# A change to a kernel

A Trainium2 kernel in Tile. Each change is traced through the code before it is run; then its result is given, and at the end why.

## The inputs

From the reference program:

~~~python
D_MODEL = 1024
BATCH = 1
SEQ = 1024
DEPTH = 2
N_MIXERS = 2
N_MLA_LAYERS = (DEPTH + 1) // 2
N_DIL_LAYERS = DEPTH // 2
MLA_HEADS = 16
MLA_NOPE = 64
MLA_ROPE = 32
MLA_QK = MLA_NOPE + MLA_ROPE
MLA_V = 64
Q_LORA = 3 * D_MODEL // 8
KV_LORA = D_MODEL // 4
MLA_IN = Q_LORA + KV_LORA + MLA_ROPE
ROPE_THETA = 10000.0
Q_BLOCK = 128
DIL_GROUPS = ((128, 1), (512, 4), (2048, 16))
N_DIL_GROUPS = len(DIL_GROUPS)
DIL_HEADS = 16
DIL_HEAD_DIM = 64
DIL_IN = N_DIL_GROUPS * 3 * DIL_HEADS * DIL_HEAD_DIM
N_BUCKETS = 32
MAX_DISTANCE = 1024
D_FF = 4 * D_MODEL
N_MOD = 6
EPS = 1e-6
kernel_name = "hybrid_mla_dilated_encoder"
_drawn_inputs = setup_inputs
def setup_inputs(seed: int = 0) -> dict:
    key = jax.random.key(seed)
    ks = jax.random.split(key, 24)
    f32 = jnp.float32
    nrm = lambda k, shape, s: jax.random.normal(k, shape, f32) * s
    gain = lambda k, shape: 1.0 + 0.05 * jax.random.normal(k, shape, f32)
    D = D_MODEL
    return {
        "x": nrm(ks[0], (BATCH, SEQ, D), 1.0),
        "c": nrm(ks[1], (BATCH, D), 1.0),
        "positions": jnp.broadcast_to(jnp.arange(SEQ, dtype=jnp.int32), (BATCH, SEQ)),
        "ada_w": nrm(ks[2], (DEPTH, D, N_MOD * D), 0.5 * D ** -0.5),
        "ada_b": nrm(ks[3], (DEPTH, N_MOD * D), 0.02),
        "norm_mix": gain(ks[4], (DEPTH, D)),
        "norm_mlp": gain(ks[5], (DEPTH, D)),
        "mlp_w1": nrm(ks[6], (DEPTH, D, D_FF), D ** -0.5),
        "mlp_w2": nrm(ks[7], (DEPTH, D_FF, D), D_FF ** -0.5),
        "mla_w_in": nrm(ks[8], (N_MLA_LAYERS, D, MLA_IN), D ** -0.5),
        "mla_g_qa": gain(ks[9], (N_MLA_LAYERS, Q_LORA)),
        "mla_w_qb": nrm(ks[10], (N_MLA_LAYERS, Q_LORA, MLA_HEADS * MLA_QK), Q_LORA ** -0.5),
        "mla_g_kva": gain(ks[11], (N_MLA_LAYERS, KV_LORA)),
        "mla_w_kvb": nrm(ks[12], (N_MLA_LAYERS, KV_LORA, MLA_HEADS * (MLA_NOPE + MLA_V)), KV_LORA ** -0.5),
        "mla_g_q": gain(ks[13], (N_MLA_LAYERS, MLA_QK)),
        "mla_g_k": gain(ks[14], (N_MLA_LAYERS, MLA_QK)),
        "mla_w_o": nrm(ks[15], (N_MLA_LAYERS, MLA_HEADS * MLA_V, D), (MLA_HEADS * MLA_V) ** -0.5),
        "dil_w_in": nrm(ks[16], (N_DIL_LAYERS, D, DIL_IN), D ** -0.5),
        "dil_g_q": gain(ks[17], (N_DIL_LAYERS, N_DIL_GROUPS, DIL_HEAD_DIM)),
        "dil_g_k": gain(ks[18], (N_DIL_LAYERS, N_DIL_GROUPS, DIL_HEAD_DIM)),
        "dil_w_o": nrm(ks[19], (N_DIL_LAYERS, DIL_HEADS * DIL_HEAD_DIM, D), (DIL_HEADS * DIL_HEAD_DIM) ** -0.5),
        "rel_bias": nrm(ks[20], (N_BUCKETS, N_DIL_GROUPS * DIL_HEADS), 0.3),
    }
def setup_inputs(seed=0):
    import zlib
    import numpy as np
    out = dict(_drawn_inputs(seed))
    spreads = {}
    factors = {'norm_mix': 8.0,
     'mla_g_qa': 8.0,
     'mla_w_qb': 2.748,
     'mla_g_kva': 8.0,
     'mla_g_q': 8.0,
     'mla_g_k': 8.0,
     'dil_g_q': 8.0,
     'dil_g_k': 8.0,
     'rel_bias': 5.849}
    for name, (base, spread) in spreads.items():
        noise = np.random.default_rng([zlib.crc32(name.encode()), seed]).standard_normal(out[name].shape)
        drawn = base * np.exp(spread * noise) if base else spread * noise
        out[name] = jnp.asarray(drawn.astype(out[name].dtype))
    for name, factor in factors.items():
        out[name] = (out[name] * factor).astype(out[name].dtype)
    return out
~~~

## The kernel

This version passes the check below. Parts that the changes do not touch are left out, as marked.

~~~python
import math
from contextlib import ExitStack
from fractions import Fraction
import concourse.bass as bass
import concourse.tile as tile
from concourse import mybir
from concourse.masks import make_identity
F32 = mybir.dt.float32
F32R = mybir.dt.float32r
F16 = mybir.dt.float16
BF16 = mybir.dt.bfloat16
I32 = mybir.dt.int32
# ... lines 13 to 15 left out
PSUM = bass.MemoryType.PSUM
DRAM = bass.MemoryType.DRAM
P = 128
D = 1024
S = 1024
# ... lines 21 to 25 left out
QK = 96
# ... lines 27 to 35 left out
class K:
    def __init__(self, ctx, tc, a, ng=29):
        self.ctx, self.tc, self.nc, self.a = ctx, tc, tc.nc, a
        nc = tc.nc
        self.cp = ctx.enter_context(tc.tile_pool(name="const", bufs=1))
        self.gp = ctx.enter_context(tc.tile_pool(name="gran", bufs=ng))
        self.tp = ctx.enter_context(tc.tile_pool(name="tmp", bufs=4))
        self.sp = ctx.enter_context(tc.tile_pool(name="small", bufs=4))
        nc.vector.memset(self.sp.tile([P, 32], F32, tag="pad", bufs=1, name="pad"), 0.0)
        self.dp = ctx.enter_context(tc.tile_pool(name="scratch", bufs=1, space=DRAM))
# ... lines 46 to 48 left out
    def aux(self, n):
        self.ax = ExitStack()
        self.ap = self.ax.enter_context(self.tc.tile_pool(name=self.nm("aux"), bufs=n, reuse_waits="tile"))
    def aux_end(self):
        self.ax.close()
    def X(self, name, shape=(P, 1024), dt=F32R):
# ... lines 55 to 57 left out
    def nm(self, s):
        self.n += 1
        return f"{s}_{self.n}"
    def G(self, name, shape=(P, 1024), dt=F32R):
        return self.gp.tile(list(shape), dt, tag="g", name=self.nm(name))
    def T(self, name, shape=(P, 512), dt=F32, tag="t2"):
        return self.tp.tile(list(shape), dt, tag=tag, name=self.nm(name))
# ... lines 65 to 73 left out
        self.ident = self.C("ident", [P, P])
# ... lines 75 to 77 left out
        self.mods = {}
# ... lines 79 to 96 left out
    def split(self, hi, lo, src, lo_eng=None):
        nc = self.nc
        nc.scalar.activation(hi, src, AF.Copy)
        (lo_eng or nc.vector).tensor_tensor(lo, src, hi.bitcast(F32), op=ALU.subtract)
# ... lines 101 to 111 left out
        for r0, r1, src in ((0, 96, "ada_b"), (96, 112, "norm_mix"), (112, 128, "norm_mlp")):
            nc.gpsimd.dma_start(out=self.rows[r0:r1, :], in_=a[src].rearrange("l (r p) -> (l r) p", p=P))
        for r0, r1, src in ((0, 3, "mla_g_qa"), (3, 5, "mla_g_kva")):
            nc.gpsimd.dma_start(out=self.rows2[r0:r1, :], in_=a[src].rearrange("o (r p) -> (o r) p", p=P))
        for r, src in ((5, "mla_g_q"), (6, "mla_g_k")):
# ... lines 117 to 127 left out
        ps = psp.tile([P, 512], F32, tag="b1", name=self.nm("psc"))
# ... lines 129 to 146 left out
        ps = psp.tile([P, 512], F32, tag=tag, name=self.nm("psac"))
# ... lines 148 to 153 left out
    def pin_from(self, mark, engine=None):
        bb = self.nc.cur_bb.bb.instructions
        last = {}
        for n, i in enumerate(bb):
            prev, last[i.engine] = last.get(i.engine), i
            if n >= mark and prev is not None and engine in (None, i.engine):
                self.tc.add_manual_dep(i, prev.name, mybir.DependencyInfo(
                    mybir.DependencyClass.NoSync, mybir.DependencyReason.DATA), reason="pin_from")
# ... lines 162 to 177 left out
    def ada_end(self, l, s, acc, row, psp, tag):
        nc = self.nc
        PS = lambda: psp.tile([P, 512], F32, tag=tag, bufs={"m": 8, "t": 3}.get(tag), name=self.nm("psac"))
# ... lines 181 to 187 left out
        ps = PS()
# ... lines 189 to 191 left out
    def ada_step(self, psp, tag, ahead=1):
# ... lines 193 to 216 left out
    def gate(self, l, k, alloc=None):
        g = (alloc or self.G)("gate", dt=F32)
        self.nc.sync.dma_start(out=g, in_=self.gates[l * 2 + k : l * 2 + k + 1, :].broadcast_to([P, 1024]))
        return g
# ... lines 221 to 229 left out
    def xhat(self, xs, alloc=None, pin=False, act=False, between=None, pinv=False):
# ... lines 231 to 251 left out
        ps = psp.tile([P, 512], F32, tag=tag, bufs={"h": 2, "m": 8}.get(tag), name=self.nm("pst"))
# ... lines 253 to 255 left out
    def h_at(self):
        Hh = [[], []]
        at = lambda k, d: Hh[k][d // 2][:, d % 2, :]
        at.tiles = Hh
        return Hh, at
    def h_store(self, Hh, d, x, mods, act=False, alloc=None, pin=False, keep=None):
# ... lines 262 to 279 left out
    def h_steps(self, xs, mods, alloc=None, halloc=None, pin=False, act=False, keep=None):
        Hh, at = self.h_at()
        xh = []
        steps = [lambda psp, tag: xh.extend(self.xhat(xs, alloc, pin, act))]
# ... lines 284 to 287 left out
    def h_forms(self, xs0, xs1, mods, xalloc):
# ... lines 289 to 291 left out
        steps = [[lambda psp, tag, x=x, i=i: xh[i].append(self.xhat1(x, xalloc)) for x in v] for i, v in
                 enumerate((xs0, xs1))]
        tt = lambda o, x, y: self.pinned(nc.vector.tensor_tensor(o, x, y, op=ALU.subtract))
        def form(name, src, pin=False):
            g = [self.G("hf", (P, 2, 512)) for _ in range(2)]
            nc.scalar.activation(g[0], src, AF.Copy)
            lo = nc.vector.tensor_tensor(g[1], src, g[0].bitcast(F32), op=ALU.subtract)
# ... lines 299 to 308 left out
        def first(psp, tag, d):
# ... lines 310 to 343 left out
    def load(self, src, shape, name, dt=F32, alloc=None, pin=False):
# ... lines 345 to 349 left out
    def wsplit(self, src, shape, name, row=None, gain=None, alloc=None):
        nc = self.nc
        raw = self.load(src, shape, name + "r")
        hi, lo = ((alloc or self.G)(name + k, shape) for k in "hl")
# ... lines 354 to 396 left out
        for name, off in (("cos", 0.25), ("sin", 0.0)):
# ... lines 398 to 427 left out
        src = self.a["mla_w_in"][0, d * P : (d + 1) * P, :]
# ... lines 429 to 432 left out
    def w_in_split(self, raw):
        hi, lo = self.G("wih", (P, 672)), self.G("wil", (P, 672))
        self.pinned(self.nc.scalar.activation(hi, raw, AF.Copy))
        self.pinned(self.nc.gpsimd.tensor_tensor(lo, raw, hi.bitcast(F32), op=ALU.subtract))
        return hi, lo
    def mla(self, xs, ada0, xs1, mods, tail):
# ... lines 439 to 449 left out
        def heads_split(i, raw):
            n, alloc = (768, 768, 768, 1024, 1024)[i], self.X if i < 4 else self.G
            hi, lo = (alloc("wh" + k, (P, n)) for k in "hl")
# ... lines 453 to 456 left out
        with tc.tile_pool(name="psA", bufs=2, space=PSUM, reuse_waits="tile") as psp:
# ... lines 458 to 466 left out
            Hh, at = self.h_at()
            B1 = lambda name: psp.tile([P, 512], F32, tag="b1", name=self.nm(name))
# ... lines 469 to 473 left out
            def project(pq, pkv, h, t, d):
                tl = slice((t % 4) * P, (t % 4 + 1) * P)
                for ps, o, n in ((pq, 0, 416), (pkv, 416, 256)):
                    hh, hl, wh, wl = h(0, d)[:, tl], h(1, d)[:, tl], wi[d][0][:, o : o + n], wi[d][1][:, o : o + n]
# ... lines 478 to 558 left out
            at1, steps = self.h_steps(xs1, mods, self.X, self.X, pin=True)
# ... lines 560 to 567 left out
            w0 = []
            for t in (4, 6):
                ps = [psums(t), psums(t + 1)]
                for d in range(ND):
                    if t == 4:
                        steps.pop(0)(psp, "b1")
                    if d > (1 if t == 4 else 4) and todo:
                        tp, m = todo.pop(0)
# ... lines 576 to 593 left out
        def prep(h, part, pt):
# ... lines 595 to 605 left out
            hi, lo = hd[n + "h"][0:QK, sl], hd[n + "l"][0:QK, sl]
# ... lines 607 to 636 left out
        with tc.tile_pool(name="psB", bufs=8, space=PSUM, reuse_waits="tile") as psp:
# ... lines 638 to 703 left out
        O = [[[None] * 4 for _ in range(2)] for _ in range(2)]
        oTd = self.dp.tile([4, 2, P, 2, 512], F32, name="moTd")
        OT = {}
        with tc.tile_pool(name="psC", bufs=2, space=PSUM, reuse_waits="tile") as psp:
            PT = lambda name: psp.tile([P, 512], F32, tag="t", bufs=3, name=self.nm(name))
            ps_av, ps_p = {}, {}
            def scores(n):
                h, kt = divmod(n, 8)
                hd = heads[h]
                ps = [psp.tile([P, 512], F32, tag="s", bufs=3, name=self.nm("pss")) for _ in range(2)]
                ks = slice(kt * P, (kt + 1) * P)
                for b in range(2):
                    qs, o = slice(b * 512, (b + 1) * 512), ps[b]
                    nc.tensor.matmul(o, hd["kh"][:, ks], hd["qh"][:, qs], start=True, stop=False)
                    nc.tensor.matmul(o, hd["kh"][0:QK, ks], hd["ql"][0:QK, qs], start=False, stop=False)
                    nc.tensor.matmul(o, hd["kl"][0:QK, ks], hd["qh"][0:QK, qs], start=False, stop=True)
                    if b == 0:
                        between(n)
                return ps
# ... lines 723 to 725 left out
            def weights(n, ps):
                p, ph, pl = self.G("p", dt=F32), self.G("ph"), self.G("pl")
# ... lines 728 to 731 left out
            def av(n):
# ... lines 733 to 736 left out
                ph, pl = ps_p.pop(n)
# ... lines 738 to 777 left out
            def spread(h):
# ... lines 779 to 781 left out
                elif pr % 2 == 0:
                    for k in range(2):
                        for th in range(2):
                            O[k][th][pr // 2] = self.X(f"oT{k}", (P, 2, 512))
                for th in range(2):
                    hi, lo = (OT["s"][k][:, th, :] if pr < 4 else O[k][th][pr // 2][:, pr % 2, :] for k in range(2))
                    self.split(hi, lo, f[:, th * 512 : (th + 1) * 512], nc.gpsimd)
                if pr < 4:
                    for k, x in enumerate(OT["s"]):
# ... lines 791 to 793 left out
            mid, late, end = {}, {}, {}
            put = lambda n, f, *x, to=todo: to.setdefault(max(n, 0), []).append(lambda: f(*x))
            for h in range(1, H):
# ... lines 797 to 801 left out
                for j, m in enumerate((10, 9, 9, 8, 7, 7, 6, 5)):
                    for b in range(2):
                        put(j // 2 if h == 1 else 8 * h - m, lambda h, j, b: rowmax(h, j, b, PT("pmx")), h, j, b, to=mid)
                put(8 * h - 4, lambda h: rowstore(h, PT("pmt")), h, to=late)
            for h in range(H):
                put(8 * h + 9, evict, h, to=end)
                put(8 * h + 12, recip, h)
                put(8 * h + 14, finish, h)
                if h % 2:
                    put(8 * h + 16, spread, h, to=end)
            mark = len(nc.cur_bb.bb.instructions)
            for n in range(N + 17):
                for f in tail.pop(n, ()):
# ... lines 815 to 817 left out
                if n < N:
                    ps = scores(n)
# ... lines 820 to 825 left out
                for f in late.pop(n, ()):
# ... lines 827 to 829 left out
                for f in end.pop(n, ()):
# ... lines 831 to 833 left out
            self.pin_from(mark)
        return O, oTd
    def reload(self, O, src, pp, th, eng=None):
        for k in range(2):
            O[k][th][pp] = self.G("oT", (P, 2, 512))
            o = O[k][th][pp] if eng is None else O[k][th][pp].bitcast(F32)
            (eng or self.nc.gpsimd).dma_start(out=o, in_=src(pp, k, th))
    def wo_raw(self, w_o, b, dp):
        return self.load(w_o[dp * 256 : (dp + 1) * 256, b * 512 : (b + 1) * 512].rearrange("(d p) f -> p d f", p=P),
                         (P, 2, 512), "wor")
    def wo_form(self, raw):
        hi, lo = (self.G("wo" + k, (P, 2, 512)) for k in "hl")
        self.split(hi, lo, raw)
        return hi, lo
# ... lines 848 to 856 stand in the diff
                    d = order[i]
                    o = [O[k][t // 4][d // 2][:, d % 2, tl] for k in range(2)]
                    w = [wo[b][d // 2][k][:, d % 2, :] for k in range(2)]
                    self.mm3(ps, o[0], o[1], w[0], w[1], i == 0, i == ND - 1)
            def finish(ps, t, b):
                ks = slice(b * 512, (b + 1) * 512)
# ... lines 863 to 869 stand in the diff
            for i in range(8 + 6):
                if i < 8:
                    pss.append(Y())
                    part(pss[i], *items[i], 0, 6)
                if i >= 6:
                    part(pss[i - 6], *items[i - 6], 6, 8)
                    finish(pss[i - 6], *items[i - 6])
                    if items[i - 6][1] == 1:
                        steps.pop(0)(psp, "h")
                        done(items[i - 6][0])
            for i, (t, b) in enumerate(items):
                ps = Y()
                part(ps, t + 4, b, 0, 8)
                finish(ps, t + 4, b)
                if b == 1:
                    steps1.pop(0)(psp, "h")
                    done(t + 4)
                for _ in range((0, 2, 2, 2, 2, 0, 0, 0)[i]):
                    steps.pop(0)(psp, "h")
                for f in more.get(i, ()):
                    f()
        return at, (at1, steps1)
    def w1_half(self, l, c):
        src = self.a["mlp_w1"][l].rearrange("(d p) f -> p d f", p=P)[:, :, c * 256 : c * 256 + P]
# ... lines 894 to 898 left out
    def mlp_early(self, l, E):
        Ls, raws = [{} for _ in range(E)], {}
# ... lines 901 to 907 left out
    def mlp7(self, l, early, R, steps, xd, out, more=(), nxt=None, keep=None):
        nc, a = self.nc, self.a
        NP = FF // 256
        tt = lambda o, x, y, op=ALU.add: nc.vector.tensor_tensor(o, x, y, op=op)
        uf = self.dp.tile([7, NP, P, 512], F32, name=f"uf{l}")
        UF = {n: i for i, n in enumerate(("L11", "S1", "L12", "L22", "S3", "S2", "S4"))}
        prod = [("L11", "R11"), ("L12", "R21"), ("S4", "R22"), ("L22", "T4"), ("S1", "T1"), ("S2", "T2"), ("S3", "T3")]
        order, order2 = ([prod[i - 1] for i in o] for o in ((1, 6, 2, 7, 5, 4, 3), (1, 6, 5, 2, 3, 7, 4)))
        with self.tc.tile_pool(name="psM", bufs=8, space=PSUM, reuse_waits="tile") as psp:
# ... lines 917 to 923 left out
            def w_sums(L, q):
                S = [self.X("ws", (P, 2, 4, P), F32) for _ in range(2)]
                L.update({f"S{2 * i + j + 1}": S[i][:, j] for i in range(2) for j in range(2)})
                q = dict(q, **{n: L[n] for n in ("S1", "S2")})
                tt(q["S1"], q["L21"], q["L22"])
                tt(q["S2"], q["S1"], q["L11"], ALU.subtract)
                tt(L["S3"], q["L11"], q["L21"], ALU.subtract)
                tt(L["S4"], q["L12"], q["S2"], ALU.subtract)
# ... lines 932 to 1011 left out
            E = len(Ls)
# ... lines 1013 to 1017 left out
            at = {ci: n for n, ci in enumerate(seq)}
            N = len(seq)
            first = [min(at[(c, i)] for i in range(7) if c >= E or i not in (0, 2)) for c in range(NP)]
# ... lines 1021 to 1075 left out
            at = lambda q, t: q[t // 2][:, t % 2, :]
            xs = [None] * 8
            last = len(dsteps) - 1
            c1, c2 = slice(0, 512), slice(512, 1024)
            V, done = {}, []
# ... lines 1081 to 1102 left out
            more = list(more)
            h = None
            for n, (i, gr) in enumerate(dsteps):
# ... lines 1106 to 1136 left out
                if gr == NP // 2 - 1:
                    done = [(i, t, ps[t]) for t in range(4)]
# ... lines 1139 to 1151 left out
        ps = psp.tile([P, 512], F32, tag="b1", name=self.nm("pse"))
# ... lines 1153 to 1156 left out
        ps = psp.tile([P, 512], F32, tag="b1", name=self.nm("psp"))
# ... lines 1158 to 1167 left out
    def bias_setup(self, bp, pos):
# ... lines 1169 to 1175 left out
        parts = []
# ... lines 1177 to 1189 left out
    def bias_even(self, bp, psp, tag):
        nc = self.nc
        writes = []
        pos, bnd, parts = self.bias_setup(bp, self.G("posrow", (P, S), I32)[0:32, :])
# ... lines 1194 to 1198 left out
        late = []
        oh = self.G("oh", (P, 3, 256), BF16)
        for g, dil in enumerate((1, 4, 16)):
# ... lines 1202 to 1215 left out
        for g in range(3):
# ... lines 1217 to 1220 left out
            V = bp.tile([P, 257], F32, tag=f"bv{g}", name=self.nm("bv"))
            nc.vector.memset(V, NEG)
            lo, hi = (0, 129) if g < 2 else (1, 128)
# ... lines 1224 to 1238 left out
    def bias_any(self):
        nc, a, tc = self.nc, self.a, self.tc
        with tc.If(self.even == 0):
            with tc.tile_pool(name="gen", bufs=2) as gp, tc.tile_pool(name="gen1", bufs=1) as g1, \
                    tc.tile_pool(name="genp", bufs=3, space=PSUM) as psp:
                pos, bnd, parts = self.bias_setup(g1, g1.tile([P, S], I32, name="gpos"))
                msk = g1.tile([P, 2, 256], F32, name="msk")
                nc.sync.dma_start(out=msk, in_=a["bounds"][:, 2:514].rearrange("p (a b) -> p a b", a=2))
                for g, dil in enumerate((1, 4, 16)):
# ... lines 1248 to 1261 left out
                    for t in range(NT):
# ... lines 1263 to 1272 left out
                        for j0 in range(64, 192, 32) if g == 2 else range(0, 256, 32):
# ... lines 1274 to 1286 left out
                            X = gp.tile([P, 8, P], BF16, name=self.nm("gx"), tag="gx")
                            self.onehot(bnd, X, dl, fd, ft)
                            ps = psp.tile([P, 8, H, 4], F32, tag="b1", name=self.nm("psg"))
# ... lines 1290 to 1306 left out
    def dil_weights(self, g, pr, alloc=None):
        w_in = self.a["dil_w_in"][0]
        raws = []
# ... lines 1310 to 1316 left out
        def split():
            out = []
            for raw in raws:
                hi, lo = self.G("wqkh", (P, 4, 256)), self.G("wqkl", (P, 4, 256))
# ... lines 1321 to 1334 left out
    def dil_v(self, xs, mods, at0, keep, w11, f11, vd):
# ... lines 1336 to 1345 left out
        V = {}
        Hh, at1 = self.h_at()
# ... lines 1348 to 1368 left out
        def out(g, t, c, o, ps, op=ALU.add):
# ... lines 1370 to 1395 left out
        A, S = {}, {}
# ... lines 1397 to 1417 left out
        def h_sums(k):
# ... lines 1419 to 1423 left out
            tt(a11, S["S1"][k], a11, ALU.subtract)
            tt(a12, a12, a11, ALU.subtract)
            nc.gpsimd.dma_start(out=hd[k], in_=a21)
        with self.tc.tile_pool(name="psV", bufs=8, space=PSUM, reuse_waits="tile") as psp:
            done = None
            load(0, "21")
            load(0, "12")
            xh = self.xhat(xs, self.X, pinv=True)
            last = len(seq) - 1
            for n, (g, i) in enumerate(seq):
                if done:
                    evict(*done)
# ... lines 1436 to 1448 left out
                if n == 1:
                    for k in range(2):
                        h_sums(k)
                    for x, k in (("S2", 0), ("S4", 2)):
                        S[x] = keep[k : k + 2]
                    h_form("S2", S.pop("S2"), self.X)
                elif 1 < n < 6:
                    x = ("S1", "S3", "L22", "S4")[n - 2]
                    h_form(x, A.pop(1) if x == "L22" else S.pop(x), self.G if x == "L22" else self.X)
                ps = [psp.tile([P, 512], F32, tag="m", name=self.nm("psv")) for _ in range(4)]
# ... lines 1459 to 1466 left out
                done = n, ps
                if 3 < n < last - 2:
                    for _ in range(2):
# ... lines 1470 to 1475 left out
                elif n == last - 1:
                    for raw in raws:
                        f = [self.G("hT" + k, (P, 2, 512)) for k in "hl"]
# ... lines 1479 to 1482 left out
                    w = w()
            evict(*done)
        return at1, w
    def dil(self, at0, at1, tail, wqk, vd):
        nc, a, tc = self.nc, self.a, self.tc
# ... lines 1488 to 1496 stand in the diff
        nc.sync.dma_start(out=gk, in_=a["dil_g_k"].rearrange("o g e -> o (g e)").broadcast_to([P, 192]).rearrange("p (g e) -> p g e", g=3))
        nc.vector.scalar_tensor_tensor(gain, gain, 64 ** -0.5, gk, op0=ALU.mult, op1=ALU.mult)
        stat = dpool.tile([P, 3, 8, 2, H], F32, name="stat", bufs=1)
        Ud = self.dp.tile([8, S, 2, P], F32, name="U")
        oTd = self.dp.tile([6, 2, P, 2, 512], F32, name="oTd")
        Sd = [self.dp.tile([S, 2 * H], F32, name=f"S{g}") for g in range(2)]
        ln14 = dpool.tile([P, 1], F32, name="ln14", bufs=1)
# ... lines 1504 to 1509 left out
        def v_load(g, c):
            x = vd[g][:, c * 256 : (c + 1) * 256]
            raws = [self.G("vraw", (P, 4, 256), F32) for _ in range(3 if g < 2 else 2)]
# ... lines 1513 to 1536 left out
        def v_parts(raws, VS, t):
            n = min(2, (9 if len(raws) == 3 else 8) - t)
            vs = D_("vs", (P, 2, 4, 192), BF16, 8)
# ... lines 1540 to 1543 left out
            nc.scalar.activation(v4[:, :, 0:64], p4, AF.Copy)
            nc.vector.tensor_tensor(r4, p4, v4[:, :, 0:64], op=ALU.subtract)
            nc.gpsimd.tensor_scalar(v4[:, :, 64:128], r4, 1.0, 1.0, op0=ALU.mult, op1=ALU.mult)
            nc.gpsimd.tensor_tensor(v4[:, :, 128:192], r4, v4[:, :, 64:128], op=ALU.subtract)
            for i in range(n):
                VS[t + i] = vs[:, i]
        def qkstep(u, tp, ps):
# ... lines 1551 to 1563 left out
        def stacks(u, tp, qn):
            ps = PS("psq")
            for k in range(2):
                for i in range(2):
                    c = i * 256 + (1 - k) * P
                    nc.tensor.transpose(ps[:, (2 * k + i) * P : (2 * k + i + 1) * P], qn[:, c : c + P], self.ident)
            s1 = 4 + tp % 2
            hi, lo = (u["k"][:, k, :].rearrange("p (s x) -> p s x", x=256)[:, tp : s1 + 1 : s1 - tp, :] for k in range(2))
            x = ps.rearrange("p (k x) -> p k x", k=2)
            nc.scalar.activation(hi, x, AF.Copy)
            nc.vector.tensor_tensor(lo, x, hi.bitcast(F32), op=ALU.subtract)
            for i in range(2):
                c = S + (tp % 2 * 2 + i) * P
                u["q"][2 * tp + i] = u["k"][:, :, c : c + P]
        def span(g, t):
            if g == 2:
                return 64, 192
            n = 8 if g == 0 else 2
            return 64 if t % n == 0 else 0, 192 if t % n == n - 1 else 256
        def products(u, t, pss, i):
            w0 = min(max(P * t - 64, 0), S - 256)
            q = u["q"].pop(t)
            for n, (a, b) in enumerate(((0, 0), (1, 0), (0, 1))):
                for e in range(2):
# ... lines 1588 to 1594 stand in the diff
            src = self.bias[g][bass.ds(idx, 1), 2 * pr : 2 * pr + 2, 0 : P * 256]
            b0, b1 = (64, 192) if g == 2 else (0, 256)
            nc.sync.dma_start(out=bt[:, :, b0:b1], in_=src.rearrange("o h (q c) -> q (o h) c", c=256)[:, :, b0:b1])
            off = min(max(P * t - 64, 0), S - 256) - (P * t - 64)
            lo, hi = span(g, t)
            p = D_("pd", (P, 2, 256), F32, 3)
            for e in range(2):
                nc.vector.tensor_tensor_reduce(
                    p[:, e, lo:hi], pss[e][:, i * 256 + lo - off : i * 256 + hi - off], bt[:, e, lo:hi], op0=ALU.add, op1=ALU.max,
                    scale=1.0, scalar=-3.0e38, accum_out=stat[:, g, t, 0, 2 * pr + e : 2 * pr + e + 1])
            nb = self.sm("dnb", 2)
            nc.scalar.activation(nb, stat[:, g, t, 0, 2 * pr : 2 * pr + 2], AF.Identity, scale=-1.0, bias=ln14)
            for e in range(2):
                nc.scalar.activation(p[:, e, lo:hi], p[:, e, lo:hi], AF.Exp, bias=nb[:, e : e + 1],
                                     accum_out=stat[:, g, t, 1, 2 * pr + e : 2 * pr + e + 1])
            if g < 2:
                if lo:
# ... lines 1612 to 1632 stand in the diff
            n = 1 if g == 2 else 2
            ps = PS("psav")
            for e in range(2):
                for b in range(n):
                    v = u["V"][t + b][:, (2 * pr + e) % 4, :]
                    o = ps[:, e * 192 : (e + 1) * 192]
                    c = slice((n * e + b) * P, (n * e + b + 1) * P)
                    nc.tensor.matmul(o, pT[:, 0, c], v, start=b == 0, stop=False)
                    nc.tensor.matmul(o[:, 0:128], pT[:, 1, c], v[:, 0:128], start=False, stop=b == n - 1)
# ... lines 1642 to 1647 left out
        O = [[[None] * 4 for _ in range(2)] for _ in range(2)]
        merged = []
        def finish(u):
# ... lines 1651 to 1674 left out
            if pr < 7:
# ... lines 1676 to 1678 left out
                merged.append((u, u["at"], (0, 1)))
            else:
                last(u, 1)
        def factors(pr, t0, n):
# ... lines 1683 to 1688 left out
            f, w = (self.sm(x, 48, bufs=4)[:, 0 : 6 * n] for x in ("mgf", "mgw"))
            nc.vector.tensor_reduce(v(M), m.rearrange("p g t h -> p t h g"), op=ALU.max, axis=AX.X)
            nc.vector.tensor_tensor(v3(f), m, b3(M), op=ALU.subtract)
# ... lines 1692 to 1706 left out
        def last(u, hf):
            merge(u, hf, factors(u["pr"], 4 * hf, 4))
            merged.append((u, u["at"], (hf,)))
        def emit(u, ths):
            pr = u["pr"]
            if pr == 6:
                for k in range(2):
                    for th in range(2):
                        O[k][th][3] = self.G(f"oT{k}", (P, 2, 512))
            for th in ths:
                ps = PS("psot")
                for i in range(4):
                    nc.tensor.transpose(ps[:, i * P : (i + 1) * P], u["U"][:, 4 * th + i, :], self.ident)
                if pr >= 6:
                    self.split(O[0][th][3][:, pr - 6, :], O[1][th][3][:, pr - 6, :], ps)
# ... lines 1722 to 1729 left out
                x = self.G("um", (P, 4, 2, P), F32)
                for i in range(2):
                    nc.sync.dma_start(out=x[64 * i : 64 * i + 64].rearrange("p t k e -> p t (k e)"), in_=v[i][:, 4 * hf : 4 * hf + 4, :])
                u["um"].append(x)
        steps = []
        for g in range(3):
# ... lines 1736 to 1741 stand in the diff
                loads[n] = self.dil_weights(*firsts[n][1:3])
        def fetch_split(n):
            if n in firsts:
                wts[firsts[n][0:3]] = loads.pop(n)()
        vtodo, VSs = {}, {}
        for n, (_, g, pr, _) in firsts.items():
# ... lines 1748 to 1754 left out
        h = [at0, at1]
        HT = [at0.tiles, at1.tiles]
        new = None
        def permute(g, dp, k):
            for th in range(2):
                x = self.G("hTp", (P, 2, 512))
                new[th][k].append(x)
                for oh in range(2):
                    src = HT[oh][k][dp].bitcast(F32)
# ... lines 1764 to 1770 left out
                    for o_, i_ in copies:
                        e = permute.n % 5
                        permute.n += 1
                        if e in (0, 2):
                            nc.scalar.activation(o_, i_, AF.Copy)
                        elif e in (1, 3):
                            nc.vector.tensor_copy(o_, i_)
                        else:
                            nc.gpsimd.tensor_scalar(o_, i_, 1.0, 1.0, op0=ALU.mult, op1=ALU.mult)
# ... lines 1780 to 1786 stand in the diff
            if n < 0:
                for f in vtodo.pop(n):
                    f()
        for n, step in enumerate(steps):
            fetch(n + 2)
            for f in vtodo.pop(n, ()):
                f()
            if step is None and perms:
# ... lines 1795 to 1798 left out
            if step is not None and n + 1 < len(steps) and steps[n + 1] is None and step[1] < 2:
                new = [[[], []], [[], []]]
                perms = [(step[1] + 1, dp, k) for dp in range(4) for k in range(2)]
                for _ in range(2):
                    permute(*perms.pop(0))
            w = None
            if step is not None:
                kind, g, pr, tp = step
                w = wts[(kind, g, pr)]
                if tp == 0:
                    units[(g, pr)] = {"g": g, "pr": pr, "q": {}, "V": VSs[(g, pr // 2)],
# ... lines 1810 to 1816 stand in the diff
                        if t_ == 7:
                            um(u_, (0, 1))
                    elif t_ in (1, 5):
                        um(u_, (t_ // 4,))
            if step is not None:
                ps = PS("psproj")
                project(h, w, ps, 0, 2 * tp)
            ready, carry = carry, []
            stk.append(stacking)
            if len(stk) > 1:
                x = stk.pop(0)
# ... lines 1828 to 1840 stand in the diff
                emit(u_, ths)
# ... lines 1842 to 1858 stand in the diff
        k = K(ctx, tc, a)
        k.setup()
        xrow = lambda t: a["x"][0, t * P : (t + 1) * P, :]
        with tc.tile_pool(name="ps0", bufs=2, space=PSUM, reuse_waits="tile") as psp:
            k.const_loads()
            xs0 = [k.load(xrow(t), (P, 1024), "x", pin=True) for t in range(4)]
# ... lines 1865 to 1870 left out
        mctx = ExitStack()
        k.mp = mctx.enter_context(tc.tile_pool(name="mla", bufs=1))
        k.ada_start([(0, s) for s in (2, 4, 3)])
        mods = lambda l, s: (lambda: (k.mods[(l, s)], k.mods[(l, s + 1)]))
        xs1 = lambda: [k.load(xrow(t), (P, 1024), "x", alloc=k.X, pin=True) for t in range(4, 8)]
        xs, wo = [], {0: [], 1: []}
        tail, raws = {}, {}
        at = lambda n, f: tail.setdefault(n, []).append(f)
        for i in range(4):
            at(113 + 2 * i, lambda i=i: raws.update({i: k.wo_raw(a["mla_w_o"][0], 0, i)}))
            at(117 + 2 * i, lambda i=i: wo[0].append(k.wo_form(raws.pop(i))))
        at(119, lambda: xs.extend(k.load(xrow(t), (P, 1024), "x", alloc=k.X) for t in range(4)))
        O, oTd = k.mla(xs0, ada0, xs1, mods(0, 0), tail)
        mctx.close()
        zctx = ExitStack()
        k.zp = zctx.enter_context(tc.tile_pool(name="ada", bufs=3, reuse_waits="tile"))
        gate = k.gate(0, 0)
        src = lambda pp, i, th: oTd[2 * pp : 2 * pp + 2, i, :, th, :].rearrange("r p f -> p r f")
        for pp in range(2):
            k.reload(O, src, pp, 0)
        wo[1] = [k.wo_load(a["mla_w_o"][0], 1, dp) for dp in range(4)]
        xs += [k.load(xrow(t), (P, 1024), "x", alloc=k.X) for t in range(4, 8)]
        for pp in range(2):
            k.reload(O, src, pp, 1)
        xm = [k.dp.tile([S, D], F32, name=f"xm{l}") for l in range(2)]
        keep_x = lambda l: (lambda t: nc.gpsimd.dma_start(out=xm[l][t * P : (t + 1) * P, :], in_=xs[t]))
        got = {}
        def early(l, E=6, n=3):
            Ls, loads, forms = k.mlp_early(l, E)
            hooks = {3: loads[:n]}
            for c in range(n):
                hooks[4 + c] = [forms[c]]
            return (Ls, [None] * n + loads[n:], [None] * n + forms[n:]), hooks
        ea, hooks = early(0)
        forms, (_, steps) = k.proj_res(O, (4, 5, 0, 1, 2, 3, 6, 7), wo, gate, xs, mods(0, 3), k.X, keep_x(0), hooks)
        xd = k.dp.tile([S, D], F32, name="xd")
        k.ada_start([(0, 5)] + [(1, s) for s in (1, 0)])
        with tc.tile_pool(name="bias", bufs=1) as bp:
# ... lines 1909 to 1915 left out
            def bias_step(psp, tag):
                if not bias:
                    bias.append(k.bias_even(bp, psp, tag))
                writes.extend(next(bias[0]) or ())
# ... lines 1920 to 1923 left out
            fill[51].append(lambda *x: got.update(w11=k.dil_w(0, "11")))
            fill[53].append(lambda *x: got.update(f11=k.w_form(got["w11"])))
            keep = []
            xs, at = k.mlp7(0, ea, forms, steps, xm[0],
                            lambda t, c, x, eng: eng.dma_start(out=xd[t * P : (t + 1) * P, c], in_=x[:, c]),
                            fill, mods(1, 0), keep)
        zctx.close()
        k.zp = None
        k.aux_end()
        k.aux(20)
        vd = k.dp.tile([3, S, D], F32, name="v")
        k.ada_start([(1, s) for s in (2, 4, 3)])
# ... lines 1936 to 1945 stand in the diff
        for t in range(NT):
            xs.append(k.X("x", dt=F32))
# ... lines 1948 to 1954 stand in the diff
        k.ada_start([(1, 5)])
        k.mlp7(1, ea, forms, steps, xm[1], store, [[]] * 8 + [[k.ada_step]] * 11)
        k.aux_end()
_INS = ["x", "c", "positions", "ada_w", "ada_b", "norm_mix", "norm_mlp", "mlp_w1", "mlp_w2", "mla_w_in", "mla_g_qa",
        "mla_w_qb", "mla_g_kva", "mla_w_kvb", "mla_g_q", "mla_g_k", "mla_w_o", "dil_w_in", "dil_g_q", "dil_g_k",
        "dil_w_o", "rel_bias"]
def shape_constants():
# ... lines 1962 to 1964 left out
    for i in range(32):
        if i < 16:
            lo, hi = -(th[i + 1] - 1), -th[i]
        elif i == 16:
            lo, hi = 1, 0
        else:
            lo, hi = th[i - 16], th[i - 15] - 1
        b[i::32, 0], b[i::32, 1] = lo, hi
# ... lines 1973 to 1976 left out
def kernel(**inputs):
# ... lines 1978 to 1986 left out
    out = nc.dram_tensor("out_0", (1, S, D), F32, kind="ExternalOutput").ap()
# ... lines 1988 to 1992 left out
~~~

## The check

Each version is built for the chip and then run in the instruction-level simulator with its race detector on. The run must end, and the outputs must be finite and agree with the reference within bounds. A version can fail by a data race, a semaphore race, a deadlock, NaN or inf, wrong values, a read of memory that it has not written, or a refusal by the build. The simulator fills memory that was never written with NaN and refuses most reads of bytes that still belong to an earlier tile. Tile gives a tile its slot at its first write; tiles of one tag take their slots in the order in which the code first writes them, while other ready work may be reordered; a deadlock over slots is found when the kernel is built.

## Change 1, to the kernel above

~~~diff
--- before.py
+++ after.py
@@ -848,9 +848,9 @@
     def wo_load(self, w_o, b, dp, alloc=None):
         src = w_o[dp * 256 : (dp + 1) * 256, b * 512 : (b + 1) * 512].rearrange("(d p) f -> p d f", p=P)
         return self.wsplit(src, (P, 2, 512), "wo", alloc=alloc)
-    def proj_res(self, O, order, wo, gate, xs, mods, xalloc, done, more):
+    def proj_res(self, O, order, wo, gate, xs, mods, xalloc, done, more, first=None):
         nc = self.nc
-        with self.tc.tile_pool(name="psO", bufs=6, space=PSUM, reuse_waits="tile") as psp:
+        with self.tc.tile_pool(name="psO", bufs=2 if first else 6, space=PSUM, reuse_waits="tile") as psp:
             def part(ps, t, b, i0, i1):
                 tl = slice((t % 4) * P, (t % 4 + 1) * P)
                 for i in range(i0, i1):
@@ -863,7 +863,10 @@
                 y = self.T("y")
                 nc.vector.tensor_tensor(y, ps, gate[:, ks], op=ALU.mult)
                 nc.vector.tensor_tensor(xs[t][:, ks], xs[t][:, ks], y, op=ALU.add)
-            Y = lambda: psp.tile([P, 512], F32, tag="y", name=self.nm("psy"))
+            def Y():
+                n = Y.n = Y.n + 1
+                return (first if first and n % 6 < 4 else psp).tile([P, 512], F32, tag="y", name=self.nm("psy"))
+            Y.n = -1
             items = [(t, b) for b in range(2) for t in range(4)]
             pss = []
             (at, steps), (at1, steps1) = self.h_forms(xs[0:4], xs[4:8], mods, xalloc)
@@ -1488,9 +1491,10 @@
         ctx = ExitStack()
         mkp = lambda name, bufs: ctx.enter_context(tc.tile_pool(name=name, bufs=bufs, reuse_waits="tile"))
         dpool = mkp("dil", 2)
-        psp = ctx.enter_context(tc.tile_pool(name="psD", bufs=8, space=PSUM, reuse_waits="tile"))
+        banks = ExitStack()
+        psp = [banks.enter_context(tc.tile_pool(name="psD", bufs=8, space=PSUM, reuse_waits="tile"))]
         D_ = lambda name, shape, dt, bufs: dpool.tile(list(shape), dt, tag=name, bufs=bufs, name=self.nm(name))
-        PS = lambda name, dt=F32: psp.tile([P, 512], dt, tag="b", name=self.nm(name))
+        PS = lambda name, dt=F32: psp[0].tile([P, 512], dt, tag="b", name=self.nm(name))
         gain = dpool.tile([P, 3, 64], F32, name="dgain", bufs=1)
         gk = self.T("dgk")[:, 0:192].rearrange("p (g e) -> p g e", g=3)
         nc.sync.dma_start(out=gain, in_=a["dil_g_q"].rearrange("o g e -> o (g e)").broadcast_to([P, 192]).rearrange("p (g e) -> p g e", g=3))
@@ -1588,7 +1592,7 @@
                     r = slice(64 * e, 64 * e + 64)
                     nc.tensor.matmul(pss[e][:, i * 256 : (i + 1) * 256], q[r, a, :], u["k"][r, b, w0 : w0 + 256],
                                      start=n == 0, stop=n == 2)
-        def scores(u, t, pss, i, hl):
+        def scores(u, t, pss, i):
             g, pr = u["g"], u["pr"]
             bt = D_("bt", (P, 2, 256), F32, 3)
             idx = self.even * (8 - t) + t
@@ -1612,21 +1616,34 @@
                     nc.gpsimd.memset(p[:, :, 0:lo], 0)
                 if hi < 256:
                     nc.gpsimd.memset(p[:, :, hi:256], 0)
-            src = p[:, :, b0:b1]
-            nc.scalar.activation(hl[:, 0], src, AF.Copy)
-            (nc.gpsimd if i or g == 2 else nc.vector).tensor_tensor(hl[:, 1], src, hl[:, 0], op=ALU.subtract)
-        def attend(pairs):
+            return p[:, :, b0:b1]
+        def attend(pairs, pe):
             pss = [PS("pss") for _ in range(2)]
             for i, (u, t) in enumerate(pairs):
                 products(u, t, pss, i)
             n = len(pairs)
-            m = 4 * P * (1 if pairs[0][0]["g"] == 2 else 2)
-            ph, pT = (D_(x, (P, 2, 8 * P), F16, 2) for x in ("ph", "pT"))
+            g = pairs[0][0]["g"]
+            m = 4 * P * (1 if g == 2 else 2)
             flat = lambda x: x.rearrange("p i c -> p (i c)")[:, 0 : n * m]
             parts = lambda x: flat(x).rearrange("p (i k c) -> p i k c", i=n, k=2)
-            for i, (u, t) in enumerate(pairs):
-                scores(u, t, pss, i, parts(ph)[:, i].rearrange("p k (h c) -> p k h c", h=2))
-            nc.sync.dma_start_transpose(out=flat(pT).rearrange("p (b q) -> p b q", q=P), in_=flat(ph))
+            if pe:
+                pT = D_("pT", (P, 2, 8 * P), F16, 2)
+                ps = PS("pspt")
+                for i, (u, t) in enumerate(pairs):
+                    p = scores(u, t, pss, i)
+                    for e in range(2):
+                        nc.tensor.transpose(ps[:, (2 * i + e) * P : (2 * i + e + 1) * P], p[:, e], self.ident)
+                x = ps[:, 0 : n * 2 * P].rearrange("p (i c) -> p i c", i=n)
+                nc.scalar.activation(parts(pT)[:, :, 0], x, AF.Copy)
+                nc.vector.tensor_tensor(parts(pT)[:, :, 1], x, parts(pT)[:, :, 0], op=ALU.subtract)
+            else:
+                ph, pT = (D_(x, (P, 2, 8 * P), F16, 2) for x in ("ph", "pT"))
+                for i, (u, t) in enumerate(pairs):
+                    p = scores(u, t, pss, i)
+                    hi, lo = (parts(ph)[:, i, k].rearrange("p (h c) -> p h c", h=2) for k in range(2))
+                    nc.scalar.activation(hi, p, AF.Copy)
+                    (nc.gpsimd if i or g == 2 else nc.vector).tensor_tensor(lo, p, hi, op=ALU.subtract)
+                nc.sync.dma_start_transpose(out=flat(pT).rearrange("p (b q) -> p b q", q=P), in_=flat(ph))
             return [(u, t, parts(pT)[:, i]) for i, (u, t) in enumerate(pairs)]
         def av(u, t, pT):
             g, pr = u["g"], u["pr"]
@@ -1736,6 +1753,7 @@
             steps += [("qk", g, pr, tp) for pr in range(8) for tp in range(4)] + [None] * (1 if g < 2 else 6)
         loads, wts = {}, {}
         mark = len(nc.cur_bb.bb.instructions)
+        end = max(n for n, x in enumerate(steps) if x is not None)
         firsts = {n: s for n, s in enumerate(steps) if s is not None and s[3] == 0}
         def fetch(n):
             if n in firsts:
@@ -1780,7 +1798,7 @@
         permute.n = 0
         perms = []
         units = {}
-        transposed, scored, ready, carry, stacking, stk, late, after = [], [], [], [], None, [], [], None
+        transposed, scored, ready, carry, stacking, stk, late = [], [], [], [], None, [], []
         src = lambda pp, i, th: oTd[2 * pp : 2 * pp + 2, th, :, i, :].rearrange("r p f -> p r f")
         wts[("qk", 0, 0)] = wqk
         for n in sorted(vtodo):
@@ -1810,7 +1828,7 @@
                                       "k": D_("kT", (P, 2, S + 512), F32R, 2), "U": self.G("U", (P, 8, P), F32)}
                 u = units[(g, pr)]
             fetch_split(n + 1)
-            transposed, scored = scored, attend(ready) if ready else []
+            transposed, scored = scored, attend(ready, n > end) if ready else []
             for u_, t_, _ in scored:
                 if u_["g"] == 2:
                     if u_["pr"] < 7:
@@ -1828,13 +1846,15 @@
                 if x is not None:
                     stacks(*x)
                     u_, tp_ = x[:2]
-                    ready = ready + ([(u_, 2 * tp_ - 1), (u_, 2 * tp_)] if tp_ else [(u_, 0)])
-                    carry = [(u_, 7)] if tp_ == 3 else []
+                    if u_["g"] == 2:
+                        ready = ready + [(u_, 2 * tp_), (u_, 2 * tp_ + 1)]
+                    else:
+                        ready = ready + ([(u_, 2 * tp_ - 1), (u_, 2 * tp_)] if tp_ else [(u_, 0)])
+                        carry = [(u_, 7)] if tp_ == 3 else []
             if step is not None:
                 project(h, w, ps, 1, 2 * tp + 1)
-                if step == ("qk", 2, 7, 3):
-                    tail()
-                    after = n + 1
+                if step[1:3] == (2, 7):
+                    tail(tp)
             late, merged[:] = late + merged, []
             while late and (step is None or late[0][1] < n):
                 u_, _, ths = late.pop(0)
@@ -1842,17 +1862,20 @@
             for x in transposed:
                 x[0]["at"] = n
                 av(*x)
-            if n == after:
-                for pp in range(3):
-                    self.reload(O, src, pp, 0, nc.sync)
             stacking = None
             if step is not None:
                 stacking = (u, tp, qkstep(u, tp, ps))
-        self.pin_from(mark, mybir.EngineType.PE)
+                if n == end:
+                    self.pin_from(mark, mybir.EngineType.PE)
+                    banks.close()
+                    first = banks.enter_context(tc.tile_pool(name="psY", bufs=4, space=PSUM, reuse_waits="tile"))
+                    psp[0] = ctx.enter_context(tc.tile_pool(name="psT", bufs=4, space=PSUM, reuse_waits="tile"))
+                    for pp in range(3):
+                        self.reload(O, src, pp, 0, nc.sync)
         ctx.close()
         for pp in range(3):
             self.reload(O, src, pp, 1, nc.sync)
-        return O
+        return O, first, banks
 def program(tc, a):
     nc = tc.nc
     with ExitStack() as ctx:
@@ -1936,10 +1959,16 @@
         at1, wqk = k.dil_v(xs[4:8], mods(1, 0), at, keep, got.pop("w11"), got.pop("f11"), vd)
         k.aux_end()
         wo = {0: [], 1: []}
-        def tail():
-            got["gate"] = k.gate(1, 0)
-            wo[0] = [k.wo_load(a["dil_w_o"][0], 0, dp) for dp in range(4)]
-        O = k.dil(at, at1, tail, wqk, vd)
+        raws = []
+        def tail(tp):
+            if tp < 2:
+                raws.append(k.wo_raw(a["dil_w_o"][0], 0, tp))
+            if tp in (2, 3):
+                wo[0].append(k.wo_form(raws.pop(0)))
+            if tp == 3:
+                got["gate"] = k.gate(1, 0)
+                wo[0].extend(k.wo_load(a["dil_w_o"][0], 0, dp) for dp in range(2, 4))
+        O, first, banks = k.dil(at, at1, tail, wqk, vd)
         k.aux(20)
         wo[1] = [k.wo_load(a["dil_w_o"][0], 1, dp, k.X) for dp in range(4)]
         xs = []
@@ -1948,7 +1977,8 @@
             for p0, n, s in k.perm(xd, 2, t):
                 nc.sync.dma_start(out=xs[t][p0 : p0 + n, :], in_=s)
         ea, hooks = early(1)
-        forms, (_, steps) = k.proj_res(O, range(8), wo, got["gate"], xs, mods(1, 3), k.X, keep_x(1), hooks)
+        forms, (_, steps) = k.proj_res(O, range(8), wo, got["gate"], xs, mods(1, 3), k.X, keep_x(1), hooks, first)
+        banks.close()
         def store(t, c, x, eng):
             for p0, n, dst in k.perm(a["out"], 2, t):
                 eng.dma_start(out=dst[:, c], in_=x[p0 : p0 + n, c])
~~~

### Trace

1. Hunks in order.
- `proj_res` gains `first`; `psO` has 2 buffers per tag when `first` is given, else 6.
- `Y` takes tag "y" tiles from `first` when `n % 6 < 4`, else from `psO`.
- `psD` (8 banks, tag "b") enters a new stack `banks`; `PS` reads `psp[0]` at each call.
- `scores` returns `p[:, :, b0:b1]` instead of splitting it.
- `attend` gains `pe`: fp32 PE transposes into "pspt", then an F16 split into `pT`.
- `end` is the last real step; `after` goes.
- `attend(ready, n > end)`.
- For g = 2, `ready` takes tiles 2tp and 2tp+1, without `carry`.
- `tail(tp)` runs in all four steps of unit (2, 7).
- At `n == end`: `pin_from`, `psD` closes, `psY` and `psT` (4 each) open, `O[..][0][0:3]` is reloaded.
- `program`: the new `tail`, `first` passed on, `banks.close()`.

2. Step numbers. g = 0 fills 0 to 31, None at 32; g = 1 fills 33 to 64, None at 65; g = 2 fills 66 to 97, None at 98 to 103. So `end` = 97 and unit (2, pr, tp) sits at 66 + 4pr + tp. `stacking` set at step m is appended to `stk` at m+1 and popped at m+2, where `stacks` runs. `attend` precedes `ready, carry = carry, []`, so those tiles are scored at m+3 and reach `av` at m+4.

3. PSUM count. Up to 97 `psD` holds 8 banks. After the close, `psY` 4 plus `psT` 4 make 8. `ctx.close()` frees `psT`, then `psO` opens beside `psY`: tag "y" with 2 and tag "h" with `bufs={"h": 2, ...}`, total 4 + 2 + 2 = 8. The layer 0 call has `first=None` and keeps 6 + 2. The closes nest: `psT` and `dil` go first, `psO` next, `psY` last. In the first loop `pss[0..5]` are open together, four in `psY` and two in `psO`. At i = 6 the tile n = 6 needs the slot of `pss[0]`, and `part(pss[i], ..., 0, 6)` is written before `part(pss[i - 6], ..., 6, 8)` in the code. The passing version had six "y" slots with the same seventh tile, and no pin covers these matmuls in the printed lines, so the scheduler may run the release of `pss[0]` first. Slot order holds: n = 6, 7 wait on n = 0, 1, finished at i = 6, 7 without needing either.

4. Does a `psD` tile outlive the close? At 97 the projection `ps` is handed to `qkstep(u, tp, ps)` before the close; `stacks` takes its result `qn` as a transpose input, which is SBUF since the PE reads only SBUF. `pss`, "psq", "psav" and "psot" are consumed inside their own functions. In `psT` one `attend` holds two "pss" and one "pspt", three of four banks, and all are released without a later allocation.

5. New pairing for g = 2. Tile t reads keys `w0 : w0 + 256`, `w0 = min(max(128t - 64, 0), 768)`. `stacks` for tp writes key slot tp, columns 256tp to 256tp + 255, and the q slot `s1`. At tp = 0 the pair is t = 0 and t = 1. For t = 0, w0 = 0 and columns 0 to 255 are written. For t = 1, w0 = 64, so the matmul streams `u["k"][r, b, 64:320]`. The old pairing scored t = 1 only after tp = 1 was stacked, which covered columns up to 511.

6. Are columns 256 to 319 written by then? Unit (2, 0): tp = 0 at step 66, stacked at 68, scored at 69. tp = 1 at step 67 is stacked at 69. In the loop body `attend(ready, ...)` stands above `stacks(*x)`, so at 69 `products(u, 1, ...)` is traced before slot 1 is written. `u["k"]` is a fresh tile, `D_("kT", (P, 2, S + 512), F32R, 2)`, so the read has no earlier writer for those 64 columns, and the later write is ordered behind the read. `products` appears in full across the printed lines and the diff context, and its width stays 256 for every g.

7. The other trips. tp = 1: t = 3, w0 = 320, reads to 575, while slot 2 (512 to 767) comes later in the same step. tp = 2: t = 5, w0 = 576, reads to 831, past 767. tp = 3: t = 6 reads 704 to 959 and t = 7 reads 768 to 1023, all written. Three tiles per unit overrun.

8. Does the stale data matter to the values? For g = 2 `span` gives 64 to 192; at t = 1 `off` = 0, so `scores` reads output columns 64 to 191, keys 128 to 255. The overrun columns are never used, and each matmul column depends only on its own key column, so the numbers would be right. The read itself still occurs. The "kT" tag has two slots; unit (2, 0) follows sixteen earlier units, and its slot still holds the keys of unit (1, 6) in those bytes. The simulator refuses this read of bytes that belong to an earlier tile, and this happens on every schedule, at step 69.

9. The `pe` path. It runs at 98, 99, 100 for tp = 1, 2, 3 of unit (2, 7), all g = 2, n = 2, m = 512. Four 128-column fp32 transposes fill the 512 columns of one bank; `p[:, e]` is columns 64 to 191, written by the Exp. `x` is (i, 256) and `parts(pT)[:, :, k]` is (i, 256), block e at `e * P`, matching `c` in `av` with n = 1. The VectorE subtract has one PSUM input, within the limit given by the Trainium skill, "PSUM — Partial Sum Buffer".

10. The moved reload. `src(pp, ...)` reads `oTd[0:6]`. Unit 5's last tile is stacked at 91, scored at 92, passes `av` at 93, and `emit` follows once `at < n`, before 97 if `finish` runs from `av`. Those lines are left out. With `scored`, t = 7 still arrives once per unit for `um`.

11. `tail`. tp = 0, 1 load dp 0, 1; tp = 2, 3 split them in order; tp = 3 appends dp 2, 3, so `wo[0]` has four entries in order. Two raw "g" granules stay live two steps, and six reloads come earlier; the full "g" count of 29 cannot be formed from the printed lines.

12. Weighing. A build failure over "g" slots or pool order is possible but not shown. The overrun read in steps 6 to 8 is certain and comes at step 69, ahead of the `pe` path and the reload. The forecast is a refused read of another tile's bytes in `u["k"]` by the score matmul of t = 1.

Verdict before the run: it reads memory that it has not written, or goes out of bounds (chance of passing: 6 in 100).

### Result

The version read memory that it had not written, or went out of bounds.

~~~text
RuntimeError: Attempt to read data for sbuf tensor kT_5754_29875 (id: 4244) accessed memory that's potentially conflicting with
  - kT_5537_28597 (line 1496, 
~~~

## Trying a fix

Steps 5 to 8 found it: `kT_5754_29875` (id 4244) is the `u["k"]` being streamed; `kT_5537_28597` is the same slot's earlier tile, and line 1496, its allocation through `D_`. The message is cut there. For g = 2, `products` must stream only the 128 keys that `scores` uses.

~~~diff
--- before.py
+++ after.py
@@ -1587,9 +1587,10 @@
         def products(u, t, pss, i):
             w0 = min(max(P * t - 64, 0), S - 256)
+            lo, hi = (P * t - w0, P * (t + 1) - w0) if u["g"] == 2 else (0, 256)
             q = u["q"].pop(t)
             for n, (a, b) in enumerate(((0, 0), (1, 0), (0, 1))):
                 for e in range(2):
                     r = slice(64 * e, 64 * e + 64)
-                    nc.tensor.matmul(pss[e][:, i * 256 : (i + 1) * 256], q[r, a, :], u["k"][r, b, w0 : w0 + 256],
+                    nc.tensor.matmul(pss[e][:, i * 256 + lo : i * 256 + hi], q[r, a, :], u["k"][r, b, w0 + lo : w0 + hi],
                                      start=n == 0, stop=n == 2)
         def scores(u, t, pss, i):
~~~

For g = 2 the matmul now streams keys 128t to 128t + 127. Tiles 2tp and 2tp + 1 together take exactly slot tp, stacked one step earlier. The output columns equal `lo - off` to `hi - off` in `scores`: 0 to 127 at t = 0, 64 to 191 at t = 1 to 6, 128 to 255 at t = 7. No allocation changes. The remaining risk lies in the unrun `pe` path, moved reload and PSUM handover, some of whose lines are left out. Chance of passing: 80 in 100.

The patched version passed the check.

The patched version passed, so no further fault showed in the `pe` path, the moved reload or the bank handover; it was not run on a chip. The patch cures the fault: each g = 2 score matmul streams only keys already stacked, and the new pairing stays, with no order added. It gives up none of the change. The "must" of the try is too strict: ending each stream at the last stacked key, column 255 at t = 1, would also have removed the refused read. `scores` needs no mending: its `off` still follows the unchanged `w0`.

## Why change 1 failed

The deciding rule is the check's own: most reads of bytes that still belong to an earlier tile are refused, a score matmul's among them, whether or not the result of those columns is used. In the passing kernel `2 * tp_ - 1` held tiles 1, 3 and 5 back until the next slot was stacked. By the code, `span` keeps only keys 128t to 128t + 127 for g = 2, so the stale columns reached no result; only the checker objects (chip not run).

The trace in hindsight. The forecast before the run was right. Step 6 decided it, setting the read of columns 256 to 319 against the order of `attend` and `stacks`; step 8 tied it to the earlier tile in the slot. The message comes from the run, so the build doubts of steps 3, 11 and 12 (banks, pool order, "g" slots) are settled. The `pe` path and the moved reload of steps 9 and 10 stand unchanged in the patched version, which settles them for the check. Step 4 rested on the left-out `qkstep` body, step 10 on the left-out `finish` call; step 3's reordering around `pss[0]` rested on the passing version. No second fault showed.

To carry over. When a change schedules a consumer earlier in a software pipeline, recompute the full range that it reads against the bytes that the code writes before it, including columns whose results are later discarded. A write later in the same step does not count.
